# A change to a kernel

A Trainium2 kernel in raw Bass. Each change is traced through the code before it is run; then its result is given, and at the end why.

## The inputs

From the reference program:

~~~python
D_MODEL = 1024
BATCH = 1
SEQ = 1024
DEPTH = 1
CHUNK = 64
HEAD_DIM = 64
A_HEADS = 8
A_KV_HEADS = 2
A_GROUP = A_HEADS // A_KV_HEADS
WINDOW = 128
WINDOW_CHUNKS = WINDOW // CHUNK
BAND = WINDOW_CHUNKS * CHUNK
B_HEADS = 4
B_V_DIM = 2 * HEAD_DIM
Q_BLOCK = 128
A_Q = A_HEADS * HEAD_DIM
A_KV = A_KV_HEADS * HEAD_DIM
B_QK = B_HEADS * 2 * HEAD_DIM
B_V = B_HEADS * B_V_DIM
D_MIX = A_Q + B_V
D_IN = A_Q + 2 * A_KV + 2 * B_QK + B_V
SPLITS = [A_Q, A_Q + A_KV, A_Q + 2 * A_KV, A_Q + 2 * A_KV + B_QK, A_Q + 2 * A_KV + 2 * B_QK]
N_BUCKETS = 32
MAX_DISTANCE = 128
D_FF = 2816
CONV_WIDTH = 3
D_PLE = 256
NEG_INF = -1e30
EPS = 1e-6
kernel_name = 'hybrid_swa_sink_diffattn_convffn_block'
_drawn_inputs = setup_inputs
def setup_inputs(seed: int = 0) -> dict:
    key = jax.random.key(seed)
    ks = jax.random.split(key, 20)
    f32 = jnp.float32
    nrm = lambda k, shp, sc: jax.random.normal(k, shp, f32) * sc
    return {
        'x': nrm(ks[0], (BATCH, SEQ, D_MODEL), 1.0),
        'p': nrm(ks[1], (DEPTH, BATCH, SEQ, D_PLE), 1.0),
        'w_in': nrm(ks[2], (DEPTH, D_MODEL, D_IN), D_MODEL ** -0.5),
        'w_out': nrm(ks[3], (DEPTH, D_MIX, D_MODEL), D_MIX ** -0.5),
        'sinks': nrm(ks[4], (DEPTH, A_HEADS), 0.5),
        'lambda_q': nrm(ks[5], (DEPTH, 2, HEAD_DIM), 0.1),
        'lambda_k': nrm(ks[6], (DEPTH, 2, HEAD_DIM), 0.1),
        'subln_gain': 1.0 + nrm(ks[7], (DEPTH, B_V_DIM), 0.02),
        'rel_bias': nrm(ks[8], (N_BUCKETS, A_HEADS + B_HEADS), 0.5),
        'norm_mix': 1.0 + nrm(ks[9], (DEPTH, D_MODEL), 0.02),
        'norm_ffn': 1.0 + nrm(ks[10], (DEPTH, D_MODEL), 0.02),
        'norm_ple': 1.0 + nrm(ks[11], (DEPTH, D_MODEL), 0.02),
        'w_ffn_in': nrm(ks[12], (DEPTH, D_MODEL, 2 * D_FF), D_MODEL ** -0.5),
        'conv_w': nrm(ks[13], (DEPTH, CONV_WIDTH, D_FF), CONV_WIDTH ** -0.5),
        'conv_b': nrm(ks[14], (DEPTH, D_FF), 0.01),
        'w_ffn_out': nrm(ks[15], (DEPTH, D_FF, D_MODEL), D_FF ** -0.5),
        'w_ple': nrm(ks[16], (DEPTH, D_PLE, D_MODEL), D_PLE ** -0.5),
        'w_ple_gate': nrm(ks[17], (DEPTH, D_MODEL, D_MODEL), D_MODEL ** -0.5),
        'norm_final': 1.0 + nrm(ks[18], (D_MODEL,), 0.02),
    }
def setup_inputs(seed=0):
    import zlib
    import numpy as np
    out = dict(_drawn_inputs(seed))
    spreads = {}
    factors = {'sinks': 64.0,
     'subln_gain': 5.159,
     'norm_mix': 2.819,
     'norm_ffn': 4.352,
     'norm_ple': 64.0,
     'conv_b': 25.338,
     'norm_final': 8.444}
    for name, (base, spread) in spreads.items():
        noise = np.random.default_rng([zlib.crc32(name.encode()), seed]).standard_normal(out[name].shape)
        drawn = base * np.exp(spread * noise) if base else spread * noise
        out[name] = __import__('jax').numpy.asarray(drawn.astype(out[name].dtype))
    for name, factor in factors.items():
        out[name] = (out[name] * factor).astype(out[name].dtype)
    return out
~~~

## The kernel

This version passes the check below. Parts that the changes do not touch are left out, as marked.

~~~python
import math
from contextlib import ExitStack
import numpy as np
import concourse.bass as bass
from concourse import mybir
F32 = mybir.dt.float32
F32R = mybir.dt.float32r
ALU = mybir.AluOpType
ACT = mybir.ActivationFunctionType
AX = mybir.AxisListType
P = 128
D = 1024
SEQ = 1024
KD = D // P
NT = SEQ // P
# ... lines 16 to 29 left out
HALF = 512
# ... lines 31 to 48 left out
def build(nc, x, p, w_in, w_out, sinks, lambda_q, lambda_k, subln_gain, rel_bias, norm_mix, norm_ffn,
# ... lines 50 to 62 left out
    act_t = sb(first, "act_t", [P, 2, KD, SEQ], F32R)
    first.close()
    act_f = sb(ctx, "act_f", [P, 2 * KD * SEQ])
    ident = sb(ctx, "ident", [P, P])
# ... lines 67 to 72 left out
    ps = ctx.enter_context(nc.psum_tensor("ps", [P, 8, HALF], F32))
# ... lines 74 to 115 left out
    xs = sb(late, "xs", [P, 2, D])
    g_ffn = sb(late, "g_ffn", [P, D])
    conv = sb(late, "conv", [P, D])
    gel = sb(late, "gel", [P, D])
    more = sb(late, "more", [P, 2 * D + HALF], F32R)
    a_buf = sb(late, "a_buf", [P, D + 8])
# ... lines 122 to 124 left out
    hx = sb(other, "hx", [P, NT, D], F32R)
# ... lines 126 to 131 left out
    def wo(k, part):
        if k < 2:
            return act_t[:, part, 2 + k, :]
        at = {4: (0, 1), 5: (2, 3), 6: (4, 5), 2: (11, 12), 3: (13, 14), 7: (10, 15)}[k][part] * D
        return wbuf[:, at:at + D]
    HALF_X = slice(0, HALF), slice(HALF, SEQ)
    t4x = wbuf[:, 6 * D:10 * D].rearrange("p (j n) -> p j n", j=4)
# ... lines 139 to 147 left out
    def w_there(eng, f, gate):
        s = 2 * (f % 2) + gate
        eng.wait_ge(raw_loaded[s] if s < 3 else S.gffn_in, (48, 48, 32, 16)[s] + 16 * (f // 2 + 1))
    def blk_there(eng, q, n):
        eng.wait_ge(wv_loaded[q], (16 if q < 5 else 0) + 16 * n)
    def s_tmp(n, f):
        if f == 0 and n <= 2:
            return gel[:, HALF_X[n - 1]]
        return xs[:, (n - 1) // 2, HALF_X[(n - 1) % 2]]
    def u_buf(f):
        return wbuf_f[:, (10 + f % 2) * D:(11 + f % 2) * D]
    def su_buf(n):
# ... lines 160 to 166 stand in the diff
    NPROD = len(order)
    nth = {o: i for i, o in enumerate(order)}
    NQ = NF // 2
    NSTEP = 7 * NQ
    NFILL = NPROD + 2 * NSTEP
# ... lines 172 to 178 left out
    misc = [conv[:, 0:HALF], conv[:, HALF:D], gel[:, 0:HALF], gel[:, HALF:D], a_buf[:, 0:HALF]]
# ... lines 180 to 184 left out
    B_RES = (1, 3, 4, 1, 5, 2, 3)
# ... lines 186 to 191 left out
        return act_f[:, (KD + r) * SEQ:(KD + r + 1) * SEQ]
    def wp_raw(k):
        return wbuf_f[:, (6 + KP + k) * D:(7 + KP + k) * D]
    def banks(r):
        return group_bank[r % 2]
# ... lines 197 to 206 stand in the diff
    g_ple, g_fin = g_ffn, raw[:, 2, :]
    p_in = xs[:, 1, :].rearrange("p (s n) -> p s n", s=2)
    u_ops = nc.dram_tensor("u_ops", (7, NQ, P, HALF), F32).ap()
    h_mem = nc.dram_tensor("h_mem", (NT, P, D), F32).ap()
    names = """a_stored ident_ready cols_in cols_t onehot_in brow_t brow_ready brow_out bias_in consts_in
    consts_ready consts_scaled gain_in sq0 ms0 pow0 xs0_ready tr0 xhi0 xlo0 wv_hi wv_lo vproj vhi vlo vshift
# ... lines 213 to 219 stand in the diff
    for n in names:
        sem(n)
    S = type("S", (), sems)
    def ring(name, n):
        return [ctx.enter_context(nc.semaphore(f"{name}{k}")) for k in range(n)]
# ... lines 225 to 264 left out
    O_ROWS = (4, 5, 6, 7, 2, 3)
    WO_ORDER = (0, 1) + O_ROWS
    WO_SPLITS = {20: (0,), 21: (1,), 25: (2,), 26: (3,), NBS + 1: (4,), NBS + 2: (5,), NBS + 3: (6,), NBS + 4: (7,)}
    def mix_dst(m, part):
# ... lines 269 to 271 left out
        return act_t[:, part, 4 + hh, i * P:(i + 1) * P]
# ... lines 273 to 276 left out
    def tile_dst(j, half, part):
        sl = slice(HALF * half, HALF * (half + 1))
        if j == 0:
            return k_a[:, part, sl]
# ... lines 281 to 283 left out
        return qk[:, st % 2, u, part, sl]
    def unit_src(u):
        src = ps[:, unit_bank(u), :]
        return src.rearrange("p (c q) -> p c q", q=CHUNK) if 1 <= u // 2 <= 4 else src
# ... lines 288 to 307 left out
    def _(sp):
# ... lines 309 to 379 left out
        def mix_a_back(kt, done):
            for e in range(2):
                sp.dma_start(bits(act_t[HD * e:HD * e + HD, :, kt, :]), mix_a_in(kt % 2, 2 * (kt // 2) + e)).then_inc(done, 16)
# ... lines 383 to 388 left out
        def load_wo(j):
            k = WO_ORDER[j]
            if j >= 3:
                sp.wait_ge(S.wo_lo, j - 2)
# ... lines 393 to 418 left out
        sp.wait_ge(S.c_done, 2 * NT)
# ... lines 420 to 422 left out
        sp.dma_start(g_ffn[:, :], row(norm_ffn, D)).then_inc(S.gffn_in, 16)
# ... lines 424 to 429 left out
        def load_g(f):
            if f >= 2:
                sp.wait_ge(S.s1, f - 1)
                sp.wait_ge(S.op_lo, nth[4, f - 2] + 1)
            sp.dma_start(w_tile(f, 1).rearrange("p (k n) -> p k n", k=KD), w_fi[:, :, DFF + f * P:DFF + (f + 1) * P]
                         ).then_inc(S.gffn_in if f % 2 else raw_loaded[1], 16)
# ... lines 436 to 454 left out
        sp.wait_ge(S.wo_lo, KD)
# ... lines 456 to 458 left out
        for i in range(NT):
            sp.wait_ge(S.h_mid, i + 1)
            sp.dma_start(h_mem[O_TILE[i]], h[:, O_TILE[i], :]).then_inc(x_again[O_TILE[i]], 16)
        sp.wait_ge(S.xs1_ready, NT)
# ... lines 463 to 468 left out
        def load_u(s):
            r, q = s // NQ, s % NQ
            if s >= 4:
                sp.wait_ge(S.op_lo, NPROD + 2 * (s - 4) + 1)
# ... lines 473 to 484 left out
        sp.wait_ge(S.op_lo, nth[4, NF - 2] + 1)
# ... lines 486 to 502 left out
        for s in range(8, NSTEP):
# ... lines 504 to 530 left out
            if s >= 5 * NQ + 4 and s < 5 * NQ + 4 + KD:
                r = s - 5 * NQ - 4
                if r == 0:
                    sp.wait_ge(S.op_lo, NPROD + 2 * 5 * NQ)
                    sp.wait_ge(S.t_low, 4 * NQ)
                sp.dma_start(wg_raw(r), w_ple_gate[r * P:(r + 1) * P, :]).then_inc(wv_loaded[r], 16)
        sp.wait_ge(S.op_lo, NPROD + 2 * (6 * NQ + 8))
# ... lines 538 to 558 left out
    def _(pool):
        nc.gpsimd.memset(ident[:, :], 0.0).then_inc(S.pool_self, 1)
        nc.gpsimd.memset(stat[:, 63:64], -0.5).then_inc(S.pool_self, 1)
        pool.wait_ge(S.pool_self, 2)
        nc.gpsimd.affine_select(out=ident[:, :], in_=ident[:, :], compare_op=ALU.not_equal, fill=1.0, base=0,
                                pattern=[[-1, P]], channel_multiplier=1).then_inc(S.ident_ready, 1)
        def power(src, dst, ready, done, n):
            pool.wait_ge(ready, n + 1)
            nc.gpsimd.tensor_tensor(dst, src, stat[:, 63:64], ALU.pow).then_inc(done, 1)
# ... lines 568 to 570 left out
        def link(ins):
            chain[0] += 1
            ins.then_inc(S.pool_self, 1)
            pool.wait_ge(S.pool_self, chain[0])
        for n in range(NBS):
# ... lines 576 to 581 left out
            link(nc.gpsimd.tensor_scalar(stat[:, st + 1:st + 2], stat[:, st:st + 1], 1.0 / P, EPS, ALU.mult, ALU.add))
            link(nc.gpsimd.tensor_tensor(stat[:, st + 2:st + 3], stat[:, st + 1:st + 2], stat[:, 63:64], ALU.pow))
            if n == 0:
                pool.wait_ge(S.consts_scaled, 1)
            link(nc.gpsimd.tensor_scalar(o, o, stat[:, st + 2:st + 3], None, ALU.mult))
# ... lines 587 to 589 left out
        def minus(dst, a, b, done):
            nc.gpsimd.tensor_tensor(dst, a, b, ALU.subtract).then_inc(done, 1)
        def plus(dst, a, b, done):
            nc.gpsimd.tensor_tensor(dst, a, b, ALU.add).then_inc(done, 1)
        def s1(f):
            w_there(pool, f, 1)
            if f == 0:
# ... lines 597 to 603 stand in the diff
        def s3(f):
# ... lines 605 to 622 stand in the diff
        s1(1)
        s3(1)
        s1(2)
        s3(2)
        def su(f):
# ... lines 628 to 630 left out
            if f % 2 == 0:
                if q >= 1:
                    pool.wait_ge(S.u_st, 112 * q)
                minus(su_buf(3), a0[:, 0:HALF], a0[:, HALF:SEQ], S.su)
# ... lines 635 to 641 left out
            minus(su_buf(2), su_buf(1), a0[:, 0:HALF], S.su)
# ... lines 643 to 645 left out
            minus(su_buf(4), a1[:, 0:HALF], su_buf(2), S.su)
# ... lines 647 to 659 left out
    def _(act):
        def copy(dst, src, done, scale=1.0):
            nc.scalar.activation(dst, src, ACT.Copy, scale=scale).then_inc(done, 1)
        def square(src, junk, acc, done):
            nc.scalar.activation(junk, src, ACT.Square, accum_out=acc).then_inc(done, 1)
        def split_v(r):
            act.wait_ge(wv_loaded[r], 16)
            copy(wv[:, 0, :, P * r:P * r + P], raws[r], S.wv_hi)
        def split_w(j):
# ... lines 669 to 673 left out
            copy(w_sl[:, j % 2, 0], w_raw[:, :, :], S.w_hi)
        def x_hi0(t):
            act.wait_ge(S.tr0, t + 1)
            b = 2 * (t % 2)
            copy(act_t[:, 0, :, t * P:(t + 1) * P], ps[:, b:b + 2, :].rearrange("p b (k n) -> p (b k) n", k=4), S.xhi0)
        for t in range(NT + 2):
# ... lines 680 to 695 left out
            if t >= 2:
# ... lines 697 to 701 left out
                copy(v_a[:, u, 0, :], ps[:, 6 + u % 2, P:2 * P], S.vhi)
            if t == 2:
                act.wait_ge(S.cols_t, 1)
                copy(cols[:, :], ps[:, 7, 0:4 * NF], S.act_self)
                act.wait_ge(S.brow_t, 1)
                copy(brow[:, :], ps[0:AH + BH, 5, 0:NREL], S.brow_ready)
# ... lines 708 to 735 left out
        def wo_hi(x):
# ... lines 737 to 750 left out
        for n in range(NA + 3):
# ... lines 752 to 762 left out
            if n < NA:
                act.wait_ge(S.a_logits, n + 1)
                for j in range(4):
                    k0 = first_key(n, j % 2)
# ... lines 767 to 777 left out
        for n in range(NBS + 5):
            if 2 <= n <= NBS + 1:
                act.wait_ge(S.b_turned, n - 1)
            for m in turned_with(n - 1):
# ... lines 782 to 786 left out
                copy(mix_dst(m, 0), y_bank(n - 1, m), S.b_yhi)
            if 2 <= n <= NBS + 1:
# ... lines 789 to 795 left out
                copy(a_t[:, 0, 0:w], psf[:, 5 * HALF:5 * HALF + w], S.b_thi)
# ... lines 797 to 806 left out
            for x in WO_SPLITS.get(n, ()):
                wo_hi(x)
# ... lines 809 to 817 left out
        def op_hi(k):
            if k < 2:
                act.wait_ge(S.oproj, 1)
            elif k < 4:
                act.wait_ge(S.o_row, 1)
            elif k < RING:
                act.wait_ge(S.oproj, NT)
            else:
                act.wait_ge(S.prod, user(k - RING) + 1)
            if k < NPROD:
                n, f = order[k]
                if n in (1, 2):
                    w_there(act, f, 0)
                    src = w_half(f, 0, n - 1)
                elif n == 4:
                    w_there(act, f, 1)
                    src = w_half(f, 1, 1)
                elif n == 5:
                    act.wait_ge(S.s1, f + 1)
                    src = s_tmp(1, f)
                elif n == 6:
                    act.wait_ge(S.s2, f + 1)
                    src = s_tmp(2, f)
                elif n == 7:
                    act.wait_ge(S.s3, f + 1)
                    src = s_tmp(3, f)
                else:
                    act.wait_ge(S.s4, f + 1)
                    src = s_tmp(4, f)
            else:
                s = (k - NPROD) // 2
                r, q = s // NQ, s % NQ
                if k % 2 == NPROD % 2:
                    act.wait_ge(x_loaded[s % 4], (64 if s % 4 < 2 else 0) + 16 * (s // 4 + 1))
                    src = u_raw(s)
                else:
                    if r == 0:
                        blk_there(act, q, 1)
                    elif r == 1:
                        blk_there(act, q, 2)
                    elif r == 2:
                        blk_there(act, q, 4)
                    else:
                        act.wait_ge(S.t_low, {3: 2 * q + 2, 4: 2 * q + 1, 5: 2 * NQ + q + 1, 6: 3 * NQ + q + 1}[r])
# ... lines 862 to 896 stand in the diff
        def pos(n, f):
            act.wait_ge(S.prod, nth[n, f] + 1)
        def fill(n, f):
            for k in fills_after(nth[n, f]):
                op_hi(k)
        def p1_out(f):
# ... lines 903 to 906 left out
            copy(p1_buf, ps[:, bank_of[1], :], S.p1_out)
        def tap0(f):
            act.wait_ge(S.c12, f + 1)
            nc.scalar.activation(conv[:, :], a_buf[:, 0:SEQ], ACT.Identity, scale=cols[:, f:f + 1],
                                 bias=cols[:, f + 3 * NF:f + 3 * NF + 1]).then_inc(S.tap0, 1)
        def gelu(f):
            act.wait_ge(S.conv_done, f + 1)
            if f >= 1:
                act.wait_ge(S.u_ready, f)
# ... lines 916 to 925 stand in the diff
        for n, f in order[0:4]:
            fill(n, f)
        fill(6, 0)
        p1_out(1)
# ... lines 930 to 952 left out
        def wg_split(r):
# ... lines 954 to 956 left out
            copy(act_t[:, 0, r, :], wg_raw(r), S.wg_hi)
        def wp_split(k):
            act.wait_ge(S.wp_in, 16 * KP)
            act.wait_ge(S.prod, NPROD + NSTEP)
            copy(wp[:, 0, k, :], wp_raw(k), S.wg_hi)
        def ple_norm(t):
# ... lines 963 to 965 left out
            square(h[:, t, :], xs[:, 0, :], stat[:, 56 + t % 2:57 + t % 2], S.sq2)
        def ple_hi(t):
# ... lines 968 to 972 left out
            copy(pt[:, t % 2, 0, :], ps[:, 5 if t < 2 else 2, 0:DPLE], S.xhi2)
# ... lines 974 to 992 left out
        for t in range(NT):
# ... lines 994 to 997 left out
            if t >= 1:
                act.wait_ge(S.h_new, t)
                square(h[:, t - 1, :], conv[:, :], stat[:, 58 + t % 2:59 + t % 2], S.sq3)
                act.wait_ge(S.sq3, t)
            if t < last:
                act.wait_ge(S.gate_done, t + 1)
                nc.scalar.activation(conv[:, :], ps[:, 3:5, :].rearrange("p b n -> p (b n)"), ACT.Sigmoid
                                     ).then_inc(S.sig_done, 1)
        for half in range(2):
            act.wait_ge(S.gate_done, last + half + 1)
            nc.scalar.activation(conv[:, HALF_X[half]], ps[:, 3 + half, :], ACT.Sigmoid).then_inc(S.sig_done, 1)
        for half in range(2):
            act.wait_ge(S.h_new, last + half + 1)
            square(h[:, last, HALF_X[half]], conv[:, HALF_X[half]], stat[:, 58 + half:59 + half], S.sq3)
    @block.vector
    def _(dve):
        self_n = [0]
        def link(ins):
            self_n[0] += 1
            ins.then_inc(S.dve_self, 1)
            dve.wait_ge(S.dve_self, self_n[0])
        def low(dst, src, hi, done, scale=None):
            if scale is None:
                ins = nc.vector.tensor_tensor(dst, src, hi.bitcast(F32), ALU.subtract)
            else:
                ins = nc.vector.scalar_tensor_tensor(out=dst, in0=src, scalar=scale, in1=hi.bitcast(F32),
                                                     op0=ALU.mult, op1=ALU.subtract)
            if done is not None:
                ins.then_inc(done, 1)
            return ins
        def mean_eps(src, dst, width, done):
            nc.vector.tensor_scalar(dst, src, 1.0 / width, EPS, ALU.mult, ALU.add).then_inc(done, 1)
        def split_v(r):
            dve.wait_ge(S.wv_hi, r + 1)
            dst = wv[:, :, :, P * r:P * r + P]
# ... lines 1033 to 1036 left out
        def x_lo0(t):
            dve.wait_ge(S.xhi0, t + 1)
            b = 2 * (t % 2)
            sl = slice(t * P, (t + 1) * P)
# ... lines 1041 to 1138 left out
        def wo_low(x):
            dve.wait_ge(S.wo_hi, x + 1)
            low(wo(WO_ORDER[x], 1), raw[:, x % 3, :], wo(WO_ORDER[x], 0), S.wo_lo)
        def c_add(c):
            sl = slice(HALF * (c % 2), HALF * (c % 2 + 1))
            dve.wait_ge(x_again[c // 2], 16)
            dve.wait_ge(S.c_done, c + 1)
            nc.vector.tensor_tensor(h[:, c // 2, sl], ps[:, c_bank(c), :], h[:, c // 2, sl], ALU.add).then_inc(S.c_added, 1)
# ... lines 1147 to 1150 left out
        for n in range(NA + 3):
            if n < NA:
# ... lines 1153 to 1157 left out
                for j in range(4):
                    g, c = j // 2, j % 2
                    k0 = first_key(n, c)
                    ins = nc.vector.tensor_tensor_reduce(
                        out=e_a(n)[:, P * j + k0:P * (j + 1)],
                        in0=ps[:, 1 + 2 * (n % 2) + g, P * c + k0:P * (c + 1)],
                        in1=bias_a[:, s, g, k0:P], scale=1.0, scalar=LOWEST, op0=ALU.add, op1=ALU.max,
                        accum_out=small[:, o + j:o + j + 1])
                    if k0:
                        nc.vector.memset(e_a(n)[:, P * j:P * j + k0], 0.0)
                link(ins)
                sink = [sinkt[:, 4 * x + 2 * s:4 * x + 2 * s + 2].unsqueeze(2).to_broadcast([P, 2, 2]) for x in range(2)]
                mx, neg, dif = (small[:, o + 4 * x:o + 4 * x + 4].rearrange("p (g c) -> p g c", g=2) for x in range(3))
                link(nc.vector.scalar_tensor_tensor(out=neg, in0=mx, scalar=-1.0, in1=sink[1], op0=ALU.mult,
                                                    op1=ALU.min))
                nc.vector.tensor_tensor(dif, neg, sink[0], ALU.add).then_inc(S.a_logits, 1)
            if n >= 3:
                m = n - 3
                dve.wait_ge(S.a_ohi, m + 1)
                low(mst_a[0:HD, 1, :], ps[0:HD, 6 + m % 2, :], mst_a[0:HD, 0, :], S.a_olo)
            if 2 <= n <= NA + 1:
                m = n - 2
                dve.wait_ge(S.a_thi, m + 1)
                low(a_t[:, 1, 0:HALF], ps[:, 5, :], a_t[:, 0, 0:HALF], S.a_tlo)
            if 1 <= n <= NA:
# ... lines 1183 to 1185 left out
                link(nc.vector.tensor_tensor(small[:, o + 20:o + 24], small[:, o + 12:o + 16], small[:, o + 16:o + 20],
                                             ALU.add))
                link(nc.vector.reciprocal(small[:, o + 24:o + 28], small[:, o + 20:o + 24]))
# ... lines 1189 to 1201 left out
        for n in range(NBS + 5):
            if 2 <= n <= NBS:
                b_diffs(n - 1)
            if 2 <= n <= NBS + 1:
# ... lines 1206 to 1208 left out
                low(a_t[:, 1, 0:w], psf[:, 5 * HALF:5 * HALF + w], a_t[:, 0, 0:w], S.b_tlo)
            for m in turned_with(n - 1):
                dve.wait_ge(S.b_yhi, turned_with(n - 1)[-1] + 1)
                low(mix_dst(m, 1), y_bank(n - 1, m), mix_dst(m, 0), S.b_ylo)
# ... lines 1213 to 1222 left out
        def minus(dst, a, b):
            return nc.vector.tensor_tensor(dst, a, b, ALU.subtract)
        def s2(f):
            dve.wait_ge(S.s1, f + 1)
            w_there(dve, f, 0)
            minus(s_tmp(2, f), s_tmp(1, f), w_half(f, 0, 0)).then_inc(S.s2, 1)
# ... lines 1229 to 1235 stand in the diff
            if k < NPROD:
                n, f = order[k]
                if n == 6:
                    s2(f)
                    if f >= 1:
                        s4(f)
                if (n, f) == (7, 0):
                    s4(0)
                src = (w_half(f, 0, n - 1) if n in (1, 2) else w_half(f, 1, 1) if n == 4
                       else s_tmp({5: 1, 6: 2, 7: 3, 3: 4}[n], f))
            else:
                s = (k - NPROD) // 2
                src = u_raw(s) if k % 2 == NPROD % 2 else res[B_RES[s // NQ]][s % NQ]
# ... lines 1249 to 1265 stand in the diff
            t, j, b = O_TILE[i], i // 2, 2 * (i % 2)
# ... lines 1267 to 1296 stand in the diff
            dve.wait_ge(S.prod, nth[n, f] + 1)
        def fill(n, f):
            for k in fills_after(nth[n, f]):
                op_lo(k)
        def c11(f):
# ... lines 1302 to 1305 left out
            nc.vector.tensor_tensor(a_buf[:, 2:2 + HALF], ps[:, bank_of[2], :], p1_buf, ALU.add).then_inc(S.c11, 1)
# ... lines 1307 to 1310 left out
        def u3(f):
# ... lines 1312 to 1315 left out
            link(nc.vector.tensor_tensor(u3_buf, ps[:, bank_of[7], :], u2_buf, ALU.add))
        def u4_c22(f):
# ... lines 1318 to 1324 left out
            nc.vector.tensor_tensor(u_buf(f)[:, HALF:SEQ], ps[:, bank_of[5], :], u3_buf, ALU.add).then_inc(S.c22, 1)
        def c21(f):
# ... lines 1327 to 1334 left out
            nc.vector.tensor_tensor(u_buf(f)[:, 0:HALF], ps[:, bank_of[4], :], u3_buf, ALU.add).then_inc(S.c21, 1)
        def c12(f):
# ... lines 1337 to 1340 left out
            nc.vector.tensor_tensor(a_buf[:, 2 + HALF:2 + SEQ], ps[:, bank_of[3], :], u2_buf, ALU.add).then_inc(S.c12, 1)
        def taps(f):
# ... lines 1343 to 1345 left out
            link(nc.vector.scalar_tensor_tensor(out=conv[:, :], in0=a_buf[:, 1:1 + SEQ], scalar=tap(1), in1=conv[:, :],
                                                op0=ALU.mult, op1=ALU.add))
            nc.vector.scalar_tensor_tensor(out=conv[:, :], in0=a_buf[:, 2:2 + SEQ], scalar=tap(2), in1=conv[:, :],
                                           op0=ALU.mult, op1=ALU.add).then_inc(S.conv_done, 1)
        def gated(f):
            dve.wait_ge(S.gelu_done, f + 1)
            dve.wait_ge(S.c21, f + 1)
# ... lines 1353 to 1362 stand in the diff
        for n, f in order[0:4]:
            fill(n, f)
        u2(0)
        fill(6, 0)
# ... lines 1367 to 1412 left out
        def ple_norm(t):
# ... lines 1414 to 1418 left out
            nc.vector.scalar_tensor_tensor(out=xs[:, 0, :], in0=h[:, t, :], scalar=stat[:, 28 + t:29 + t],
                                           in1=g_ple[:, :], op0=ALU.mult, op1=ALU.mult).then_inc(S.xs2_ready, 1)
        def ple_lo(t):
            dve.wait_ge(S.xhi2, t + 1)
            b = 3 if t < 2 else 0
            low(ut[:, t % 2, 1, :], ps[:, b:b + 2, :].rearrange("p b n -> p (b n)"), ut[:, t % 2, 0, :], None)
            low(pt[:, t % 2, 1, :], ps[:, 5 if t < 2 else 2, 0:DPLE], pt[:, t % 2, 0, :], S.xlo2)
        def w_sum(dst, a, b, n):
            minus(dst, a, b).then_inc(S.t_low, 1)
# ... lines 1428 to 1471 left out
        for t in range(NT):
            if t >= 1:
# ... lines 1474 to 1479 left out
                nc.vector.tensor_tensor(h[:, m, :], conv[:, :], h[:, m, :], ALU.add).then_inc(S.h_new, 1)
# ... lines 1481 to 1494 left out
        for half in range(2):
            sl = HALF_X[half]
            dve.wait_ge(S.sig_done, m + half + 1)
            nc.vector.tensor_tensor(conv[:, sl], ps[:, 5 + half, :], conv[:, sl], ALU.mult).then_inc(S.gated, 1)
            dve.wait_ge(S.gated, m + half + 1)
            nc.vector.tensor_tensor(h[:, m, sl], conv[:, sl], h[:, m, sl], ALU.add).then_inc(S.h_new, 1)
# ... lines 1501 to 1505 left out
        for half in range(2):
            sl = HALF_X[half]
            nc.vector.scalar_tensor_tensor(out=gel[:, sl], in0=h[:, m, sl], scalar=stat[:, 44 + m:45 + m],
                                           in1=g_fin[:, sl], op0=ALU.mult, op1=ALU.mult).then_inc(S.o_ready, 1)
    @block.tensor
    def _(pe):
# ... lines 1512 to 1514 left out
        def turn8(src, bank, done):
            for k in range(KD):
                ins = nc.tensor.transpose(psf[:, bank * HALF + k * P:bank * HALF + (k + 1) * P],
                                          src[:, k * P:(k + 1) * P], ident[:, :])
            ins.then_inc(done, 1)
# ... lines 1520 to 1547 left out
        nc.tensor.transpose(ps[:, 7, 0:4 * NF], prow[0:4 * NF, :], ident[0:4 * NF, 0:4 * NF]).then_inc(S.cols_t, 1)
# ... lines 1549 to 1579 left out
        def c_unit(c):
            t, half = c // 2, c % 2
            if c == 0:
                pe.wait_ge(S.wo_lo, C_ROWS)
                pe.wait_ge(S.mix_c, 16 * 2 * C_ROWS)
                pe.wait_ge(S.unit_lo, NUNIT)
            else:
                if c in c_units(NBS + 1):
                    pe.wait_ge(S.b_exp, 2 * NBS)
                pe.wait_ge(S.c_added, c - 1 if c_bank(c - 1) != c_bank(c) else c)
# ... lines 1590 to 1593 left out
            ins.then_inc(S.c_done, 1)
# ... lines 1595 to 1600 left out
        def b_score(n):
# ... lines 1602 to 1609 left out
            if n == NBS - 4:
                pe.wait_ge(S.c_added, c_units(n)[0])
# ... lines 1612 to 1621 left out
        for n in range(NA + 3):
            if n < NA:
# ... lines 1624 to 1628 left out
                for c in range(2):
                    ch = 2 * t + c
                    k0 = first_key(n, c)
# ... lines 1632 to 1638 left out
            if n >= 3:
# ... lines 1640 to 1645 left out
                for g in range(2):
                    for c in range(2):
# ... lines 1648 to 1650 left out
                        else:
                            kr, vt = slice(0, P), (m % NT if c else NT + m % NT)
                        for z, (a, b) in enumerate(SPLIT3):
# ... lines 1654 to 1656 left out
            if 2 <= n <= NA + 1:
# ... lines 1658 to 1661 left out
                for j in range(4):
                    ins = nc.tensor.transpose(ps[:, 5, P * j:P * (j + 1)], e_a(m)[:, P * j:P * (j + 1)],
                                              ident[:, :])
# ... lines 1665 to 1669 left out
        def y_turn(n):
            for y in turned_with(n - 1):
                pe.wait_ge(S.b_ylo, y + 1)
            for y in turned_with(n):
                pe.wait_ge(S.b_y, y + 1)
                nc.tensor.transpose(y_bank(n, y), y_t[y % 2], ident[:, :]).then_inc(S.b_yturned, 1)
        for n in range(NBS + 2):
# ... lines 1677 to 1685 left out
            if 1 <= n <= NBS:
# ... lines 1687 to 1689 left out
                for k in range(nk):
                    ins = nc.tensor.transpose(psf[:, 5 * HALF + k * P:5 * HALF + (k + 1) * P],
                                              e_t[:, m % 2, 0, k * P:(k + 1) * P], ident[:, :])
# ... lines 1693 to 1705 left out
        def oproj(i, rows, last_use=False):
            t = O_TILE[i]
            for k in rows:
                if i <= 1:
                    pe.wait_ge(S.wo_lo, WO_ORDER.index(k) + 1)
                    if k == 2:
                        pe.wait_ge(S.mix_23, 16 * 4)
                for n, (a, b) in enumerate(SPLIT3):
                    for half in range(2):
                        ins = mm(ps[:, 2 * (i % 2) + half, :], act_t[:, a, k, t * P:(t + 1) * P],
                                 wo(k, b)[:, HALF * half:HALF * (half + 1)],
                                 k == O_ROWS[0] and n == 0, k == O_ROWS[-1] and n == 2)
            if rows[-1] == O_ROWS[-1]:
                ins.then_inc(S.oproj, 1)
            if last_use:
                ins.then_inc(S.o_row, 1)
        for c in c_units(NBS + 2):
            c_unit(c)
        pe.wait_ge(S.mix_45, 16 * 4)
        pe.wait_ge(S.b_exp, 2 * NBS)
        oproj(1, O_ROWS[:2])
        y_turn(NBS + 2)
        pe.wait_ge(S.c_added, 2 * NT)
        oproj(0, O_ROWS[:2])
        y_turn(NBS + 3)
        pe.wait_ge(S.b_ylo, 3 * NT)
        oproj(0, O_ROWS[2:3])
        oproj(1, O_ROWS[2:3])
        pe.wait_ge(S.b_ylo, NBS)
        oproj(0, O_ROWS[3:4])
# ... lines 1736 to 1762 stand in the diff
            oproj(i, O_ROWS[:1], i == NT - 1)
# ... lines 1764 to 1781 stand in the diff
        x_t1 = [[act_t[:, b, k, HALF:SEQ] for k in range(4)] for b in range(2)]
        x_t2 = [[hx[:, 0:4, HALF * b + k * P:HALF * b + (k + 1) * P] for k in range(4)] for b in range(2)]
        x_t3 = [[hx[:, 4:8, HALF * b + k * P:HALF * b + (k + 1) * P] for k in range(4)] for b in range(2)]
        x_t4 = [[t4x[:, :, HALF * b + k * P:HALF * b + (k + 1) * P] for k in range(4)] for b in range(2)]
        def product(n, f, x):
            i = nth[n, f]
            pe.wait_ge(S.op_lo, i + 1)
            dst = ps[:, bank_of[n], :]
            if n in (4, 6, 7):
                dst = dst.rearrange("p (j n) -> p j n", j=4)
            for k in range(4):
                for z, (a, b) in enumerate(SPLIT3):
                    ins = mm(dst, op(i)[:, a, k * P:(k + 1) * P], x[b][k], k == 0 and z == 0,
# ... lines 1795 to 1818 left out
                pe.wait_ge(S.c21, f)
            product(4, f, x_t4)
        def p3(f):
            if f >= 1:
# ... lines 1823 to 1840 stand in the diff
            p7(f)
            p5(f)
            p4(f)
            p3(f)
# ... lines 1845 to 1852 left out
        def step(r, q):
            s = NQ * r + q
            if q == 0:
# ... lines 1856 to 1859 left out
                elif r == 1:
# ... lines 1861 to 1863 left out
            pe.wait_ge(S.op_lo, NPROD + 2 * s + 2)
            u, w = op(NPROD + 2 * s), op(NPROD + 2 * s + 1)
            for j in range(4):
                for z, (a, b) in enumerate(SPLIT3):
# ... lines 1868 to 1870 left out
        def ple_turn(t):
# ... lines 1872 to 1875 left out
            for k in range(KP):
                nc.tensor.transpose(ps[:, 5 if t < 2 else 2, k * P:(k + 1) * P], p_in[:, t % 2, k * P:(k + 1) * P],
                                    ident[:, :])
            turn8(xs[:, 0, :], 3 if t < 2 else 0, S.tr2)
# ... lines 1880 to 1887 left out
        def gate(t, halves):
            for k in range(KD):
                if t == 0:
                    pe.wait_ge(S.wg_lo, k + 1)
                for n, (a, b) in enumerate(SPLIT3):
                    for half in halves:
                        ins = mm(ps[:, 3 + half, :], ut[:, t % 2, a, k * P:(k + 1) * P],
                                 act_t[:, b, k, HALF * half:HALF * (half + 1)],
                                 k == 0 and n == 0, k == KD - 1 and n == 2)
            ins.then_inc(S.gate_done, 1)
        def p_wp(t, halves):
            for k in range(KP):
                for n, (a, b) in enumerate(SPLIT3):
# ... lines 1901 to 1939 left out
        elif name not in ('rel_bias', 'norm_final'):
# ... lines 1941 to 1953 left out
~~~

## The check

Each version is built for the chip and then run in the instruction-level simulator with its race detector on. The run must end, and the outputs must be finite and agree with the reference within bounds. A version can fail by a data race, a semaphore race, a deadlock, NaN or inf, wrong values, a read of memory that it has not written, or a refusal by the build. The simulator fills memory that was never written with NaN and refuses most reads of bytes that still belong to an earlier tile. The race detector takes semaphore waits and drains, with what follows from them, as order. Queue order serves between TensorE's matmuls and transposes, except in the row-tile case below; on another engine it does not order a compute instruction's write after an earlier compute instruction's read, whatever the distance. It also counts as data races, when nothing orders them, two engines on one PSUM bank and 32-partition quadrant, reads included; two matmuls from different row tiles of one tiling mode into one bank and quadrant; and two Pool instructions in which different Q7 cores both read or both write the same 16 partitions, the cores being counted from each operand's start partition. A wait on an engine's compute instruction covers its earlier compute instructions. Most reads of SBUF or PSUM bytes last written under another tensor's name are refused, padding included.

## Change 1, to the kernel above

~~~diff
--- before.py
+++ after.py
@@ -160,7 +160,7 @@
         return wbuf_f[:, 12 * D + HALF * (n - 1):12 * D + HALF * n]
     p1_buf, u2_buf = wbuf_f[:, 14 * D:14 * D + HALF], wbuf_f[:, 14 * D + HALF:15 * D]
     u3_buf = more_f[:, 2 * D:2 * D + HALF]
-    t_tmp = {1: conv[:, 0:HALF], 2: conv[:, HALF:D], 3: u3_buf, 4: a_buf[:, HALF + 4:D + 4]}
+    t_tmp = {1: u3_buf, 2: conv[:, 0:HALF], 3: conv[:, HALF:D], 4: a_buf[:, HALF + 4:D + 4]}
     bank_of = {1: 0, 2: 1, 6: 2, 7: 3, 5: 4, 4: 5, 3: 6}
     order = [(1, 0), (2, 0), (1, 1), (2, 1)] + [(n, f) for f in range(2) for n in (6, 7, 5, 4, 3)]
     order += [(n, f) for f in range(2, NF) for n in (1, 2, 6, 7, 5, 4, 3)]
@@ -197,10 +197,10 @@
     def u_raw(s):
         return raw[:, s % 4 // 2, HALF_X[s % 2]]
     O_TILE = (0, 4, 1, 5, 2, 6, 3, 7)
-    turn_no = {(1, 0): 1, (2, 0): 2, (3, 0): 3, (1, 1): 4, (4, 0): 5, (2, 1): 6, (3, 1): 7, (1, 2): 8, (4, 1): 9,
-               (2, 2): 10, (3, 2): 11, (1, 3): 12, (4, 2): 13, (2, 3): 14, (3, 3): 15, (4, 3): 16}
-    def turn_bank(g, j):
-        return 4 if turn_no[g, j] % 2 else 6
+    turn_no = {(g, j): 2 * j + g for g in (1, 2) for j in range(4)}
+    split_order = [(1, 0)] + [x for j in (1, 2, 3) for x in ((2, j - 1), (5, j - 1), (3, j - 1), (1, j), (4, j - 1))]
+    split_order += [(3, 3), (5, 3), (4, 3), (2, 3)]
+    split_no = {x: n + 1 for n, x in enumerate(split_order)}
     ut = wbuf[:, 10 * D:14 * D].rearrange("p (s l n) -> p s l n", s=2, l=2)
     pt = wbuf[:, 14 * D:15 * D].rearrange("p (s l n) -> p s l n", s=2, l=2)
     wp = wbuf[:, 6 * D:10 * D].rearrange("p (l k n) -> p l k n", l=2, k=KP)
@@ -213,7 +213,7 @@
     w_loaded w_hi w_lo unit_done unit_hi unit_lo
     a_scores a_logits a_exp a_probs a_turned a_thi a_tlo a_pv a_ohi a_olo
     b_scores b_max b_exp b_diff b_turned b_thi b_tlo b_pv b_part b_sum b_sq b_y b_yturned b_yhi b_ylo
-    wo_hi wo_lo mix_c mix_45 mix_23 c_done c_added oproj h_mid sq1 ms1 pow1 xs1_ready tr1 xhi1 xlo1 gffn_in o_row
+    wo_hi wo_lo mix_c mix_45 mix_23 c_done c_added oproj h_mid sq1 ms1 pow1 xs1_ready tr1 xhi1 xlo1 gffn_in o_row b12
     t_tok t3_tok op_hi op_lo prod s1 s2 s3 s4 p1_out u2 u4 tap0 c11 c12 c21 c22 conv_done gelu_done
     u_ready su u_st pad_zero t_low h_fin wp_in wg_hi wg_lo gple_in gfin_in sq2 ms2 pow2 xs2_ready tr2 xhi2 xlo2 gate_done pp_done
     sig_done gated h_new sq3 ms3 pow3 o_ready o_stored dve_self act_self pool_self""".split()
@@ -597,7 +597,6 @@
                 pool.wait_ge(S.oproj, 1)
             if f == 1:
                 pool.wait_ge(S.tr1, turn_no[2, 3])
-                pool.wait_ge(S.t_tok, 4)
             if f >= 2:
                 pool.wait_ge(S.op_lo, nth[5, f - 1] + 1)
             plus(s_tmp(1, f), w_half(f, 1, 0), w_half(f, 1, 1), S.s1)
@@ -605,18 +604,11 @@
             w_there(pool, f, 0)
             if f == 0:
                 pool.wait_ge(S.tr1, turn_no[2, 3])
-                pool.wait_ge(S.t_tok, 4)
-                pool.wait_ge(S.t3_tok, 4)
             else:
                 pool.wait_ge(S.op_lo, nth[7, f - 1] + 1)
             minus(s_tmp(3, f), w_half(f, 0, 0), w_half(f, 1, 0), S.s3)
         for i in range(NT):
             power(stat[:, i:i + 1], stat[:, 8 + i:9 + i], S.ms1, S.pow1, i)
-            if i % 2 == 1:
-                pool.wait_ge(S.xs1_ready, i + 1)
-                if i >= 3:
-                    pool.wait_ge(S.tr1, turn_no[3, i // 2 - 1])
-                minus(t_tmp[3], xs[:, 1, HALF:D], xs[:, 1, 0:HALF], S.t3_tok)
             if i == 4:
                 s1(0)
         s3(0)
@@ -862,35 +854,44 @@
                     src = res[B_RES[r]][q]
             copy(op(k)[:, 0, :], src, S.op_hi)
         def x_hi(g, j):
-            act.wait_ge(S.tr1, turn_no[g, j])
-            b = turn_bank(g, j)
-            src = ps[:, b:b + 2, :]
-            if g <= 2:
-                t = j + 4 * (g - 1)
-                copy(act_t[:, 0, :, t * P:(t + 1) * P], src.rearrange("p b (k n) -> p (b k) n", k=4), S.xhi1)
+            if g == 1:
+                act.wait_ge(S.tr1, turn_no[1, j])
+                copy(act_t[:, 0, :, j * P:(j + 1) * P], ps[:, 4:6, :].rearrange("p b (k n) -> p (b k) n", k=4), S.xhi1)
+            elif g == 2:
+                act.wait_ge(S.t3_tok, j + 1)
+                copy(act_t[:, 0, 4:8, (j + 4) * P:(j + 5) * P], ps[:, 7, :].rearrange("p (k n) -> p k n", k=4), S.xhi1)
+            elif g == 5:
+                act.wait_ge(S.t3_tok, j + 1)
+                copy(act_t[:, 0, 0:4, (j + 4) * P:(j + 5) * P], t_tmp[1].rearrange("p (k n) -> p k n", k=4), S.xhi1)
             elif g == 3:
+                act.wait_ge(S.t3_tok, j + 1)
                 act.wait_ge(x_again[j], 32)
                 act.wait_ge(x_again[j + 4], 32)
-                copy(hx[:, :, 0:HALF].rearrange("p (u j) n -> p u j n", u=2)[:, :, j, :], src, S.xhi1)
+                copy(hx[:, :, 0:HALF].rearrange("p (u j) n -> p u j n", u=2)[:, :, j, :],
+                     conv[:, :].rearrange("p (u n) -> p u n", u=2), S.xhi1)
             else:
-                copy(t4x[:, j, 0:HALF], ps[:, b, :], S.xhi1)
+                act.wait_ge(S.t_tok, j + 1)
+                copy(t4x[:, j, 0:HALF], t_tmp[4], S.xhi1)
+        def b12(j):
+            act.wait_ge(S.tr1, turn_no[2, j])
+            if j >= 1:
+                act.wait_ge(S.xlo1, split_no[3, j - 1])
+            copy(t_tmp[3], ps[:, 6, :], S.b12)
         for i in range(NT):
             j = i // 2
             if i == 2:
                 x_hi(1, 0)
             if i >= 3 and i % 2 == 1:
-                x_hi(2, j - 1)
-                x_hi(3, j - 1)
                 if i == NT - 1:
                     op_hi(2)
                     op_hi(3)
-                x_hi(1, j)
-                x_hi(4, j - 1)
+                for g, pair in ((2, j - 1), (5, j - 1), (3, j - 1), (1, j), (4, j - 1)):
+                    x_hi(g, pair)
+            if i >= 2 and i % 2 == 0:
+                b12(j - 1)
             act.wait_ge(S.h_mid, i + 1)
             if i >= 2:
                 act.wait_ge(S.tr1, turn_no[1 + i % 2, j - 1])
-                act.wait_ge(S.t_tok, j)
-                act.wait_ge(S.t3_tok, j)
             square(h[:, O_TILE[i], :], xs[:, i % 2, :], stat[:, 56 + i % 2:57 + i % 2], S.sq1)
             if i in (4, 6):
                 op_hi(i // 2 - 2)
@@ -916,10 +917,12 @@
             nc.scalar.activation(gel[:, :], conv[:, :], ACT.Gelu).then_inc(S.gelu_done, 1)
         p1_out(0)
         op_hi(4)
-        x_hi(2, 3)
+        b12(3)
         x_hi(3, 3)
+        x_hi(5, 3)
         op_hi(5)
         x_hi(4, 3)
+        x_hi(2, 3)
         op_hi(6)
         op_hi(7)
         op_hi(8)
@@ -1229,7 +1232,6 @@
         def s4(f):
             if f == 0:
                 dve.wait_ge(S.tr1, turn_no[2, 3])
-                dve.wait_ge(S.t3_tok, 4)
             dve.wait_ge(S.s2, f + 1)
             minus(s_tmp(4, f), w_half(f, 0, 1), s_tmp(2, f)).then_inc(S.s4, 1)
         def op_lo(k):
@@ -1249,17 +1251,29 @@
             dve.wait_ge(S.op_hi, k + 1)
             low(op(k)[:, 1, :], src, op(k)[:, 0, :], S.op_lo)
         def x_lo(g, j):
-            dve.wait_ge(S.xhi1, turn_no[g, j])
-            b = turn_bank(g, j)
-            src = ps[:, b:b + 2, :]
-            if g <= 2:
-                sl = slice((j + 4 * (g - 1)) * P, (j + 4 * (g - 1) + 1) * P)
-                low(act_t[:, 1, :, sl], src.rearrange("p b (k n) -> p (b k) n", k=4), act_t[:, 0, :, sl], S.xlo1)
+            dve.wait_ge(S.xhi1, split_no[g, j])
+            if g == 1:
+                sl = slice(j * P, (j + 1) * P)
+                low(act_t[:, 1, :, sl], ps[:, 4:6, :].rearrange("p b (k n) -> p (b k) n", k=4), act_t[:, 0, :, sl], S.xlo1)
+            elif g in (2, 5):
+                sl, k0 = slice((j + 4) * P, (j + 5) * P), 4 if g == 2 else 0
+                src = ps[:, 7, :] if g == 2 else t_tmp[1]
+                low(act_t[:, 1, k0:k0 + 4, sl], src.rearrange("p (k n) -> p k n", k=4), act_t[:, 0, k0:k0 + 4, sl], S.xlo1)
             elif g == 3:
                 dst = hx[:, :, :].rearrange("p (u j) n -> p u j n", u=2)[:, :, j, :]
-                low(dst[:, :, HALF:D], src, dst[:, :, 0:HALF], S.xlo1)
+                low(dst[:, :, HALF:D], conv[:, :].rearrange("p (u n) -> p u n", u=2), dst[:, :, 0:HALF], S.xlo1)
             else:
-                low(t4x[:, j, HALF:D], ps[:, b, :], t4x[:, j, 0:HALF], S.xlo1)
+                low(t4x[:, j, HALF:D], t_tmp[4], t4x[:, j, 0:HALF], S.xlo1)
+        def sums_12(j):
+            dve.wait_ge(S.tr1, turn_no[2, j])
+            if j >= 1:
+                dve.wait_ge(S.xlo1, split_no[4, j - 1])
+            dve.wait_ge(S.b12, j + 1)
+            link(minus(t_tmp[1], t_tmp[3], ps[:, 4, :]))
+            link(minus(t_tmp[2], ps[:, 7, :], t_tmp[1]))
+        def sums_34(j):
+            minus(t_tmp[3], ps[:, 7, :], t_tmp[3]).then_inc(S.t3_tok, 1)
+            minus(t_tmp[4], ps[:, 5, :], t_tmp[2]).then_inc(S.t_tok, 1)
         dve.wait_ge(S.gffn_in, 16)
         nc.vector.memset(a_buf[:, 0:2], 0.0).then_inc(S.pad_zero, 1)
         for i in range(NT):
@@ -1267,30 +1281,25 @@
             if i == 2:
                 x_lo(1, 0)
             if i >= 3 and i % 2 == 1:
-                x_lo(2, j - 1)
-                x_lo(3, j - 1)
-                if i == NT - 1:
-                    op_lo(2)
-                    op_lo(3)
-                x_lo(1, j)
-                x_lo(4, j - 1)
+                for g, pair in ((2, j - 1), (5, j - 1), (3, j - 1), (1, j)):
+                    x_lo(g, pair)
             dve.wait_ge(S.oproj, i + 1)
             nc.vector.tensor_tensor(h[:, t, :], ps[:, b:b + 2, :].rearrange("p b n -> p (b n)"), h[:, t, :],
                                     ALU.add).then_inc(S.h_mid, 1)
+            if i >= 2 and i % 2 == 0:
+                sums_12(j - 1)
+            if i >= 3 and i % 2 == 1:
+                x_lo(4, j - 1)
             dve.wait_ge(S.sq1, i + 1)
             mean_eps(stat[:, 56 + i % 2:57 + i % 2], stat[:, i:i + 1], D, S.ms1)
+            if i >= 2 and i % 2 == 0:
+                sums_34(j - 1)
+            if i == NT - 1:
+                op_lo(2)
+                op_lo(3)
             dve.wait_ge(S.pow1, i + 1)
             nc.vector.scalar_tensor_tensor(out=xs[:, i % 2, :], in0=h[:, t, :], scalar=stat[:, 8 + i:9 + i],
                                            in1=g_ffn[:, :], op0=ALU.mult, op1=ALU.mult).then_inc(S.xs1_ready, 1)
-            if i % 2 == 1:
-                dve.wait_ge(S.xs1_ready, i + 1)
-                if j >= 1:
-                    dve.wait_ge(S.tr1, turn_no[3, j - 1])
-                link(minus(t_tmp[1], xs[:, 1, 0:HALF], xs[:, 0, 0:HALF]))
-                link(minus(t_tmp[2], xs[:, 1, HALF:D], t_tmp[1]))
-                if j >= 1:
-                    dve.wait_ge(S.tr1, turn_no[4, j - 1])
-                minus(t_tmp[4], xs[:, 0, HALF:D], t_tmp[2]).then_inc(S.t_tok, 1)
             if i in (4, 6):
                 op_lo(i // 2 - 2)
         def pos(n, f):
@@ -1353,10 +1362,13 @@
             nc.vector.tensor_tensor(u_buf(f), u_buf(f), gel[:, :], ALU.mult).then_inc(S.u_ready, 1)
         op_lo(4)
         c11(0)
-        x_lo(2, 3)
+        sums_12(3)
+        sums_34(3)
         x_lo(3, 3)
+        x_lo(5, 3)
         op_lo(5)
         x_lo(4, 3)
+        x_lo(2, 3)
         op_lo(6)
         op_lo(7)
         op_lo(8)
@@ -1736,27 +1748,12 @@
         oproj(1, O_ROWS[3:4])
         oproj(0, O_ROWS[4:])
         oproj(1, O_ROWS[4:])
-        def turn4(src, bank):
-            for k in range(4):
-                ins = nc.tensor.transpose(ps[:, bank, k * P:(k + 1) * P], src[:, k * P:(k + 1) * P], ident[:, :])
-            return ins
         def x_turn(g, j):
-            n, b = turn_no[g, j], turn_bank(g, j)
-            if n >= 3:
-                pe.wait_ge(S.xlo1, n - 2)
-            if g == 1:
-                pe.wait_ge(S.xs1_ready, 2 * j + 1)
-                turn8(xs[:, 0, :], b, S.tr1)
-            elif g == 2:
-                pe.wait_ge(S.t_tok, j + 1)
-                turn4(t_tmp[1], b)
-                turn4(xs[:, 1, HALF:D], b + 1).then_inc(S.tr1, 1)
-            elif g == 3:
-                pe.wait_ge(S.t3_tok, j + 1)
-                turn4(t_tmp[2], b)
-                turn4(t_tmp[3], b + 1).then_inc(S.tr1, 1)
-            else:
-                turn4(t_tmp[4], b).then_inc(S.tr1, 1)
+            pe.wait_ge(S.xs1_ready, 2 * j + g)
+            if j >= 1:
+                pe.wait_ge(S.t_tok, j)
+                pe.wait_ge(S.xlo1, split_no[g, j - 1])
+            turn8(xs[:, g - 1, :], 2 + 2 * g, S.tr1)
         for i in range(2, NT):
             j = i // 2
             pe.wait_ge(S.h_mid, i - 1)
@@ -1764,18 +1761,17 @@
             if i == 2:
                 oproj(i, O_ROWS[1:3])
                 x_turn(1, 0)
-                oproj(i, O_ROWS[3:])
+                oproj(i, O_ROWS[3:5])
+                x_turn(2, 0)
+                oproj(i, O_ROWS[5:])
             elif i % 2 == 1:
+                oproj(i, O_ROWS[1:4])
+                x_turn(1, j)
+                oproj(i, O_ROWS[4:])
+            else:
+                oproj(i, O_ROWS[1:5])
                 x_turn(2, j - 1)
-                oproj(i, O_ROWS[1:2])
-                x_turn(3, j - 1)
-                oproj(i, O_ROWS[2:4])
-                x_turn(1, j)
-                oproj(i, O_ROWS[4:5])
-                x_turn(4, j - 1)
                 oproj(i, O_ROWS[5:])
-            else:
-                oproj(i, O_ROWS[1:])
         x_b11 = [[act_t[:, b, k, 0:HALF] for k in range(4)] for b in range(2)]
         x_b21 = [[act_t[:, b, 4 + k, 0:HALF] for k in range(4)] for b in range(2)]
         x_b22 = [[act_t[:, b, 4 + k, HALF:SEQ] for k in range(4)] for b in range(2)]
@@ -1823,18 +1819,16 @@
                 pe.wait_ge(S.c12, f)
             product(3, f, x_b22)
         pe.wait_ge(S.h_mid, NT - 1)
-        pe.wait_ge(S.xlo1, turn_no[1, 3])
+        pe.wait_ge(S.xlo1, split_no[1, 3])
         p1(0)
         p2(0)
+        x_turn(2, 3)
         p1(1)
-        x_turn(2, 3)
-        x_turn(3, 3)
         p2(1)
-        x_turn(4, 3)
         pe.wait_ge(S.h_mid, NT)
-        pe.wait_ge(S.xlo1, turn_no[3, 3])
+        pe.wait_ge(S.xlo1, split_no[3, 3])
         p6(0)
-        pe.wait_ge(S.xlo1, turn_no[4, 3])
+        pe.wait_ge(S.xlo1, split_no[2, 3])
         for f in range(2):
             if f == 1:
                 p6(1)
~~~

### Trace

1. The hunks in diff order.
- `t_tmp`: 1 becomes `u3_buf`, 2 and 3 become the halves of `conv`, and 4 stays in `a_buf`.
- `turn_no` covers only g = 1, 2. `split_order` and `split_no` are new, and `turn_bank` goes.
- Semaphore `b12` is added.
- Pool: `s1`/`s3` lose the token waits, and the t3 subtraction leaves the loop.
- ACT: `x_hi` is rewritten and gains g = 5. `b12` copies bank 6 to `t_tmp[3]`. The square's token waits go, and the tail order changes.
- DVE: `s4` loses a wait, `x_lo` is rewritten, `sums_12`/`sums_34` are added, `op_lo(2)`, `op_lo(3)` move later, and the tail changes.
- PE: `turn4` goes, `x_turn` becomes one `turn8` into banks 4-5 or 6-7, its places change, and the waits before the products change.

2. Does the algebra hold? Banks 4, 5 hold the transposed halves of `xs[:,0]`, and banks 6, 7 those of `xs[:,1]`. Before: t1 = x1a-x0a, t2 = x1b-t1, t3 = x1b-x1a, t4 = x0b-t2. Now `minus(t_tmp[1], t_tmp[3], ps[:, 4, :])` has t_tmp[3] = bank 6, so t1 matches. `minus(t_tmp[2], ps[:, 7, :], t_tmp[1])`, `minus(t_tmp[3], ps[:, 7, :], t_tmp[3])` and `minus(t_tmp[4], ps[:, 5, :], t_tmp[2])` also match. Transposing first commutes with subtraction. Targets: g=5 puts t1 in `act_t` rows 0-3 of tile j+4, g=2 puts x1b in rows 4-7, g=3 puts t2, t3 in `hx` at u = 0, 1, and g=4 puts t4 in `t4x`. Same places as before.

3. Are the operands legal? Each `minus` has one PSUM input, which the Trainium skill's PSUM page requires of VectorE. Pool touches no PSUM. `conv` as (u n) is [P,2,512], like the `hx` slice. Bank 7 as (k n) is [P,4,128], like `act_t[:, 0, 4:8, …]`. `turn8(xs[:, g - 1, :], 2 + 2 * g, S.tr1)` fills banks 4-5 and 6-7. The o-projection uses banks 0-3.

4. Do the counters match issue order? PE turns: i=2 gives (1,0),(2,0); i=3 (1,1); i=4 (2,1); i=5 (1,2); i=6 (2,2); i=7 (1,3); then (2,3) after `p2(0)`. Numbers 1 to 8 agree with 2j+g. `split_no`: (1,0)=1; (2,0),(5,0),(3,0),(1,1),(4,0) = 2..6; then 7..11; then 12..16 with (1,3)=15; the tail (3,3),(5,3),(4,3),(2,3) = 17..20. ACT issues this order. DVE puts `x_lo(4, j-1)` after the h add, but still after (1,j). Tails agree.

5. First trip, for deadlock. PE i=2 needs `xs1_ready` 1 and 2, produced at DVE i=0, 1. ACT i=2 does `x_hi(1,0)` on tr1>=1 and `b12(0)` on tr1>=2, before waiting on h_mid 3. DVE i=2 does `x_lo(1,0)`, waits oproj 3, increments h_mid to 3, and does `sums_12(0)` on tr1>=2 and b12>=1. ACT can then square, so sq1 reaches 3, and `sums_34(0)` and xs follow. PE i=3's `x_turn(1,1)` needs xs1_ready 3, t_tok 1, xlo1 1: all from DVE i<=2. DVE i=3 needs xhi1 up to 5, then oproj 4. ACT issues 2..6 before waiting on h_mid 4. No cycle.

6. Middle trip i=4: `x_turn(2,1)` needs xs1_ready 4, t_tok 1 and xlo1>=2, all from DVE i<=3. `b12(1)` needs tr1>=4 and xlo1>=4. `sums_12(1)` needs xlo1>=6, its own earlier work. The trip runs.

7. Last trip i=7: ACT's `op_hi(2)` waits o_row, raised by PE's first row group at i=7, which needs h_mid 6. ACT then issues splits 12..16. `x_turn(1,3)` needs xs1_ready 7, t_tok 3, xlo1>=10, all from DVE i=6 or earlier. DVE reaches 15, then oproj 8, then 16. The late `op_lo(2)` waits only for an ACT copy already ahead of the splits.

8. The tail: `p1(0)` needs xlo1>=15. `x_turn(2,3)` needs xs1_ready 8, t_tok 3, xlo1>=12. ACT's `p1_out(0)` and `op_hi(4)` need p1 and s2(0), the latter issued inside `op_lo(4)`. Then b12(3) and DVE's sums see tr1 8. `op_hi(5)` needs Pool's `s3(0)`, which also waits tr1 8. `p6(0)` needs 17, and the products after it need 20, which DVE reaches before `op_lo(6)`. Ring users still fall on earlier products. No cycle in the printed lines; RING itself is left out.

9. PSUM collisions. Bank 4: could `sums_12(j)` meet ACT's `x_hi(1,j)`? The b12 increment follows that copy on ACT, and `x_lo(1,j)` waited on it. Bank 6 is read only by `b12`. Bank 7: ACT's `x_hi(2,j)` waits t3_tok, whose instruction is the last DVE sum on bank 7; `x_lo(2,j)` waits xhi1. Bank 5: t4 against `x_hi(1,j+1)` is closed because that turn waits t_tok j+1. Rewrites of banks 6-7 wait t_tok j and `split_no[2, j-1]`; the b12 read is inside the t_tok chain. At the end, `p5`, `p4`, `p3` on banks 4, 5, 6 come after xlo1>=20. Closed.

10. SBUF reuse. t_tmp[3]: `b12(j)` overwrites conv's upper half after `act.wait_ge(S.xlo1, split_no[3, j - 1])`; that DVE read itself followed ACT's read. t_tmp[1], [2], [4]: `sums_12` waits xlo1 for (4,j-1), the pair's last split in trips below 3, so every ACT and DVE read is covered. RAW inside DVE is held by `link`. The in-place t3 follows the linked read. For j=3 the later writers are `u3`, `c12` and `tap0`, which follow products behind xlo1>=20. `c11(0)` writes a_buf 2..513 while t4 starts at 516: disjoint.

11. Removed waits. `xs` had DVE and Pool readers needing the tokens; now PE alone reads it for turning. ACT's square at i=5 overwrites slot 1 after tr1>=`turn_no[2,1]`=4, the turn of i=3. At i=4 it waits 3, the turn of i=2. `s3(0)`, `s4(0)` and `s1(1)` wait tr1>=8, which also carries DVE's xs writes through xs1_ready. Is the stat accumulator safe? tr1 carries xs1_ready i-1, hence the older mean read. Closed.

12. `act_t` and `hx`: `x_hi(5,0)` writes rows 0-3 of tile 4 after t3_tok 1, behind oproj(1). `x_hi(3,j)` keeps both x_again>=32 waits, and t3_tok covers DVE's last reads of h. ACT's first write to conv waits tr1>=2, which reaches back through DVE, ACT and Pool. Omitted lines might use tokens or counts, which cannot be checked.

13. Weighing: no fault appears in the printed lines. The riskiest new access is ACT's `b12` writing `conv[:, HALF:D]` across engines, closed by its xlo1 wait and the b12 wait in `sums_12`. The second is bank 7 shared by DVE and ACT, closed by t3_tok. The forecast is a pass.

Verdict before the run: it passes the check (chance of passing: 87 in 100).

### Result

The version passed the check.

## Why change 1 passed

A near version failed with a data race:

~~~text
PsumBankConflict: PSUM bank conflict (core 0): DVE READ(ps) and the earlier Activation READ(ps) both use PSUM bank 7, partitions 0-31, and nothing orders them: the earlier instruction is Activation instruction #405 and engine DVE is only synchronized with Activation instructions through #403.
Prior Instruction I-2631 : ACT Activation wait:S[tr1]>=2 out=[dt.float32r@act_t_set+4608:[[16384, 128], [1024, 4], [1, 128]]] in=[dt.float32@ps_set+3584:[[4096, 128], [1, 512]], 0, 1, 0] func=ActivationFunctionType.Copy  update:S[xhi1]++1
[cut]
~~~

From that version to this one:

~~~diff
--- before.py
+++ after.py
@@ -859,5 +859,5 @@
                 copy(act_t[:, 0, :, j * P:(j + 1) * P], ps[:, 4:6, :].rearrange("p b (k n) -> p (b k) n", k=4), S.xhi1)
             elif g == 2:
-                act.wait_ge(S.tr1, turn_no[2, j])
+                act.wait_ge(S.t3_tok, j + 1)
                 copy(act_t[:, 0, 4:8, (j + 4) * P:(j + 5) * P], ps[:, 7, :].rearrange("p (k n) -> p k n", k=4), S.xhi1)
             elif g == 5:
~~~

The riskiest new sharing is PSUM bank 7. After `turn8` fills it, `sums_12(j)` and `sums_34(j)` read it on DVE for t2 and t3, while `x_hi(2, j)` copies it on ACT. The deciding rule comes from the stated check and the message: two engines on one bank and quadrant conflict, reads included. The Trainium skill's PSUM page says the same of the chip.

Here `act.wait_ge(S.t3_tok, j + 1)` precedes that copy. The t3 subtraction that raises `t3_tok` is DVE's last sum on bank 7, and a wait on it covers t2. DVE's own `x_lo(2, j)` then waits on `xhi1`.

The near version differed only in that wait: `act.wait_ge(S.tr1, turn_no[2, j])`. Its message names an ACT copy with `wait:S[tr1]>=2`, which is `turn_no[2, 0]`. The input `ps_set+3584` is 7 × 512, bank 7, and the output `act_t_set+4608` is 4 × 1024 + 512, row 4 of tile 4, so this is `x_hi(2, 0)`. `tr1` shows only that PE had finished. The line of the DVE read is cut from the message. It is t2 in `sums_12(0)` or t3 in `sums_34(0)`; the waits ahead of them, on `b12` and `sq1`, cover only ACT instructions before this copy.

The trace in hindsight. The forecast was right. Step 9 decided it: "Bank 7: ACT's `x_hi(2,j)` waits t3_tok, whose instruction is the last DVE sum on bank 7". The near run failed once that wait was replaced.

The recounted `turn_no` values 1 to 8, `split_no` values 1 to 20, and the a_buf ranges (2..513 against 516 on) agree with the code.

Step 8 left RING open and step 12 left omitted lines that might use the tokens or counts; the pass settles both for the simulator only.

To carry over. When a change moves vector sums onto a PSUM bank that ScalarE also copies, check that each engine's read waits on the other engine's last read there, since a wait on the TensorE write alone does not order two readers.
